# Transformer layer with paged stick-breaking attention, dilated attention and product-key experts

A Trainium2 kernel in raw Bass, and a series of changes to it. Each change is traced through the code, then its result is given.

The kernel runs one layer for 256 prompt tokens and 8 decode tokens: modulation and normalisation, projections, stick-breaking and dilated attention, an output projection, and a product-key expert layer. The sync queue loads constants, cache pages and window rows, while the Pool queue streams weight chunks and later gathers expert rows by index into the slots of `R`. The tensor engine multiplies into the banks of `ps`, and the scalar and vector engines empty those banks, evaluate the functions and choose the top 16 keys. All ordering is written by hand: an instruction raises a named semaphore, and the consumer waits for a count, which inside a loop is built from the loop index. The vector engine also waits on its own counts, through `step` and `Count`, before it uses buffers that its earlier instructions touched.

## The inputs

The reference program's inputs, by name, type and shape:

~~~text
x_prompt: float32 [1, 256, 1024]
x_sample: float32 [8, 1, 1024]
cache_sb_k: float32 [1, 160, 128, 8, 64]
cache_sb_v: float32 [1, 160, 128, 8, 64]
cache_dil_k: float32 [1, 8, 2048, 8, 64]
cache_dil_v: float32 [1, 8, 2048, 8, 64]
page_table: int32 [8, 16]
c_prompt: float32 [1, 1024]
c_sample: float32 [8, 1024]
w_ada: float32 [1, 1024, 6144]
b_ada: float32 [1, 6144]
norm_mix: float32 [1, 1024]
w_in: float32 [1, 1024, 3072]
sb_bias: float32 [1, 8]
norm_out_sb: float32 [1, 512]
norm_out_dil: float32 [1, 512]
w_out: float32 [1, 1024, 1024]
norm_ffn: float32 [1, 1024]
w_peer_q: float32 [1, 1024, 2048]
peer_sub_keys: float32 [1, 8, 2, 128, 128]
peer_u: float32 [1, 16384, 1024]
peer_v: float32 [1, 16384, 1024]
norm_final: float32 [1024]
~~~

## The kernel

This version passes the check below. Parts that the changes do not touch are left out, as marked.

~~~python
from contextlib import ExitStack
import numpy as np
import concourse.bass as bass
from concourse import mybir
F32 = mybir.dt.float32
I32 = mybir.dt.int32
U32 = mybir.dt.uint32
ALU = mybir.AluOpType
ACT = mybir.ActivationFunctionType
AX = mybir.AxisListType.X
P = 128
D = 1024
KC = D // P
SEQ = 256
NB = 8
NTOK = SEQ + NB
HD = 64
NH = 8
DG = NH * HD
NPG = 16
PAST = NPG * P
WC = 256
WSLOTS = 4
ADA_CH, QKV_CH, OUT_CH, PQ_CH = 6 * D // WC, 6 * DG // WC, D // WC, 2 * D // WC
QA, KA, VA, QB_, KB_, VB_ = (DG * n for n in range(6))
KVP = 2
KVS = 4
CPB = NPG // KVP
TOPK = 16
NKEY = 128
NSLOT = 8
DIL_ROWS = 96
EPS = 1e-6
SCALE = HD ** -0.5
LOWEST = -3.0e38
MASKED = -1.0e30
_CONST = {}
# ... lines 38 to 42 left out
NCONST = _at
def constants():
    c = np.zeros((P, NCONST), np.float32)
    def put(name, a):
        at, n = _CONST[name]
        c[:a.shape[0], at:at + n] = a.reshape(a.shape[0], n)
# ... lines 49 to 53 left out
    def count(d):
        d = np.asarray(d)
        return sum(((d >= 0) & (d <= w) & (d % s == 0)).astype(np.float32) for w, s in ((128, 1), (512, 4), (2048, 16)))
    cnt = np.concatenate([count(p - f), count(P + p - f), count(p - f)], 1)
    put("cnt", cnt)
# ... lines 59 to 64 left out
    scnt = np.tile(count(np.concatenate([P - np.arange(P), mid, long])), (NB * NH, 1))
    put("scnt", scnt)
    put("sbias", np.where(scnt > 0, 0.0, MASKED).astype(np.float32))
    inv = np.float32(500000.0) ** (-np.arange(8, dtype=np.float32) / np.float32(8))
    pos = np.concatenate([np.arange(SEQ), np.full(P, PAST)]).astype(np.float32)
    ang = (pos[:, None] * inv[None, :]).astype(np.float32)
    rope = np.concatenate([np.cos(ang), np.sin(ang)], 1).reshape(3, P, 16).transpose(1, 0, 2)
    put("rope", np.ascontiguousarray(rope).astype(np.float32))
    put("hmask", (np.arange(NH)[:, None] == (np.arange(DG) // HD)[None, :]).astype(np.float32))
    put("unit8", np.tile(np.eye(8, dtype=np.float32).reshape(1, 64), (P, 1)))
    put("iota", np.tile(np.arange(TOPK, dtype=np.float32), (P, 1)))
    return c
class Count:
    def __init__(self, sem, base=0):
        self.sem, self.base, self.n = sem, base, 0
    def inc(self, instruction):
        instruction.then_inc(self.sem, 1)
        self.n += 1
    def value(self):
        return self.base + self.n
    def wait(self, eng):
        eng.wait_ge(self.sem, self.value())
def build(nc, A):
    ctx = ExitStack()
    with ctx:
        def sb(name, shape, dt=F32):
            return ctx.enter_context(nc.sbuf_tensor(name, shape, dt))
        def sem(name):
            return ctx.enter_context(nc.semaphore(name))
        const = sb("const", [P, NCONST])
        def cst(name):
            at, n = _CONST[name]
            return const[:, at:at + n]
        ident, tri, ones, later = cst("ident"), cst("tri"), cst("ones"), cst("later")
        m_rows = sb("m_rows", [9, 4, D])
        m_all = sb("m_all", [P, 4, D])
        x = sb("x", [P, 3, D])
        H = sb("H", [P, 3, D])
        HT = sb("HT", [P, KC * NTOK])
        QKV = sb("QKV", [P, 3, 6 * DG])
        R = sb("R", [P, NSLOT, 2 * D])
        Z = sb("Z", [P, 3, NPG * NB * NH])
# ... lines 107 to 114 left out
        gcol = sb("gcol", [P, KC])
        pages = sb("pages", [1, NB * NPG], I32)
        stat = sb("stat", [P, 32])
        ast = sb("ast", [P, 2, NPG, NH])
        selst = sb("selst", [NH, 2, NB])
        msk = sb("msk", [NH, DG])
        gall = sb("gall", [P, 24, TOPK])
        idxf = sb("idxf", [P, 24, TOPK])
        idx = sb("idx", [P, 24, TOPK], I32)
        idst = sb("idst", [P, 2, TOPK], I32)
        gst = sb("gst", [P, TOPK])
        dots = sb("dots", [P, TOPK])
        gel = sb("gel", [P, TOPK])
        wgt = sb("wgt", [P, TOPK])
# ... lines 129 to 131 left out
        W = [R[:, s, :].rearrange("p (c n) -> p c n", c=KC) for s in range(WSLOTS)]
        KV = [Rf[:, WSLOTS * 2048 + s * 1024:WSLOTS * 2048 + (s + 1) * 1024].rearrange("p (g n) -> p g n", g=KVP)
              for s in range(KVS)]
        DK = [R[:, WSLOTS + s, 0:3 * DG].rearrange("p (g n) -> p g n", g=3) for s in range(2)]
        subk = R[:, WSLOTS, :].rearrange("p (g n) -> p g n", g=16)
        QB = Rf[:, 6 * 2048:8 * 2048].rearrange("p (b n) -> p b n", b=NB)
# ... lines 138 to 147 left out
        S = Qf[:, 0:24 * 2 * NKEY].rearrange("p (i c n) -> p i c n", i=24, c=2)
# ... lines 149 to 156 left out
        tst = tsm[:, 200:204]
        tiu = [sb("tiu0", [P, TOPK], U32), sb("tiu1", [P, TOPK], U32)]
        ciu = sb("ciu", [P, TOPK], U32)
        cint = sb("cint", [P, 2, TOPK], U32)
        ps = ctx.enter_context(nc.psum_tensor("ps", [P, 8, 512], F32))
        names = """c_in x_in small_in w_used sel_ready ada_mm ada_ev bc_mm bc_ev cs_ready cT_mm cT_ev m1_ready
          h_ssq h_rt h_ready hT_mm hT_ev qkv_ev qb_mm qb_ev k_used rot_done new_out kv_out z_l z_abs z_suf
          z_s z_e zz_a dk_used qd_mm qd_ev dT_mm dm_ready de_ready dp_ready dU_mm pd_ev st_ready t_mm t_ev
          sc_mm s_l s_t s_L s_mm s_a s_e s_am o_mm o_ev d_zm d_e d_p d_tr d_pT d_o d_oe ast_ready v_used
          msk_ready oA_mm vd_used pdst_ready mskd_ready oB_mm mg_ready mg_mm mg_ev out_ev m2_ready bc2_mm
          bc2_ev pq_mm pq_ev score_mm score_ev top_done id_st g_st dot_done gel_done w_done diag_done
          e_used ff_ready f_rt y_ready y_out sidx_mm sidx_ready hb_mm sdot sgel swd sacc copied dve act
          kst dst sbs dis tks subk_in z_v topsm tope fin_in""".split()
        s = {n: sem(n) for n in names}
        w_ready = [sem(f"w_ready{n}") for n in range(WSLOTS)]
        k_ready = [sem(f"k_ready{n}") for n in range(KVS)]
        v_ready = [sem(f"v_ready{n}") for n in range(KVS)]
        dk_ready = [sem(f"dk_ready{n}") for n in range(2)]
        dv_ready = [sem(f"dv_ready{n}") for n in range(2)]
        e_ready = [sem(f"e_ready{n}") for n in range(NSLOT)]
        TP = [P, P, NB]
        DILS = ((0, P, bass.ds(PAST - P, P)), (1, DIL_ROWS, bass.ds(PAST - 512, DIL_ROWS, step=4)),
                (2, DIL_ROWS, bass.ds(0, DIL_ROWS, step=16)))
        block = ctx.enter_context(nc.Block())
        wait_value = {eng: eng.alloc_register("wait_value") for eng in (nc.vector, nc.tensor, nc.gpsimd)}
        def wait_apart(eng, semaphore, value):
            if not isinstance(value, int):
                eng.reg_mov(wait_value[eng], value)
                value = wait_value[eng]
            eng.wait_ge(s["c_in"], 64)
            eng.wait_ge(semaphore, value)
        @block.sync
        def _(sp):
            sp.dma_start(const[:, :], A["consts"]).then_inc(s["c_in"], 16)
            sp.dma_start(cwork[0], A["c9"]).then_inc(s["c_in"], 16)
            sp.dma_start(cwork[2], A["norm_mix"].to_broadcast([9, D])).then_inc(s["c_in"], 16)
            sp.dma_start(b24[:, :], A["b_ada"]).then_inc(s["c_in"], 16)
            for t in range(3):
                sp.dma_start(x[0:TP[t], t, :], A["x"][t * P:t * P + TP[t], :]).then_inc(s["x_in"], 16)
            sp.dma_start(nffn[:, :], A["norm_ffn"].to_broadcast([9, D])).then_inc(s["small_in"], 16)
            sp.dma_start(sbb[:, :], A["sb_bias"].to_broadcast([P, NH])).then_inc(s["small_in"], 16)
            sp.dma_start(gcol[:, :], A["g_out"]).then_inc(s["small_in"], 16)
            sp.dma_start(pages[:, :], A["pages"]).then_inc(s["small_in"], 16)
            sp.wait_ge(s["small_in"], 64)
            def page_chunk(b, c, cache, ready, waits):
                for sm, v in waits:
                    sp.wait_ge(sm, v)
                for g in range(KVP):
                    page = sp.value_load(pages[0:1, bass.ds(b * NPG + c * KVP + g, 1)], min_val=0, max_val=159)
                    sp.dma_start(KV[c % KVS][:, g, :],
                                 cache[bass.ds(page, 1)].rearrange("a p n -> (a p) n")).then_inc(ready[c % KVS], 16)
            def copy_window(b):
                for src, dst in ((A["dil_k"], A["dil_k_s"]), (A["dil_v"], A["dil_v_s"])):
                    n = (PAST - 1) * DG // 4
                    for q in range(4):
                        sp.dma_start(dst[bass.ds(b, 1), bass.ds(q * n, n)].rearrange("a (r n) -> (a r) n", r=P),
                                     src[bass.ds(b, 1), bass.ds(DG + q * n, n)].rearrange("a (r n) -> (a r) n", r=P)
                                     ).then_inc(s["copied"], 16)
# ... lines 215 to 229 left out
            def window_keys(b, slot, src, new, ready, waits):
                for sm, v in waits:
                    sp.wait_ge(sm, v)
                rows = src[bass.ds(b, 1), :].rearrange("a (r n) -> (a r) n", n=DG)
                for g, n, sel in DILS:
                    sp.dma_start(DK[slot][0:n, g, :], rows[sel, :]).then_inc(ready[slot], 16)
                sp.dma_start(DK[slot][DIL_ROWS:DIL_ROWS + 1, 1, :],
                             new[bass.ds(b, 1), (PAST - 1) * DG:]).then_inc(ready[slot], 16)
# ... lines 238 to 267 left out
            sp.wait_ge(s["y_out"], 48)
        @block.gpsimd
        def _(pool):
            rounds = (ADA_CH + QKV_CH + OUT_CH + PQ_CH) // WSLOTS
            for k in range(WSLOTS):
                pool.dma_start(R[:, k, :], A["wts"][k]).then_inc(w_ready[k], 16)
            with pool.Fori(1, rounds) as r:
                for k in range(WSLOTS):
                    pool.wait_ge(s["w_used"], r * WSLOTS + (k - WSLOTS + 1))
                    pool.dma_start(R[:, k, :], A["wts"][bass.ds(r * WSLOTS + k, 1)].rearrange("a p n -> (a p) n")
                                   ).then_inc(w_ready[k], 16)
            def head_rows(i, par, first):
                pool.wait_ge(s["top_done"], i + 1)
                pool.tensor_copy(idst[:, par, :], idx[:, bass.ds(i, 1), :].rearrange("p a n -> p (a n)")
                                 ).then_inc(s["id_st"], 1)
                wait_apart(pool, s["id_st"], i + 1)
                for k in range(TOPK):
                    if not (first and k < NSLOT):
                        wait_apart(pool, s["e_used"], i * TOPK + (k - NSLOT + 1))
                    pool.indirect_dma_start(
                        out=R[:, k % NSLOT, :], out_offset=None, in_=A["uv"],
                        in_offset=bass.IndirectOffsetOnAxis(ap=idst[:, par, k:k + 1], axis=0),
                    ).then_inc(e_ready[k % NSLOT], 16)
            head_rows(0, 0, True)
            head_rows(1, 1, False)
            with pool.Fori(1, NH) as i:
                head_rows(i * 2, 0, False)
                head_rows(i * 2 + 1, 1, False)
            pool.wait_ge(s["sidx_ready"], 1)
            for b in range(NB):
                pool.wait_ge(s["e_used"], 2 * NH * TOPK - NSLOT + b + 1)
                pool.indirect_dma_start(
                    out=R[:, b, :], out_offset=None, in_=A["uv"],
                    in_offset=bass.IndirectOffsetOnAxis(ap=idx[:, 0, b:b + 1], axis=0),
                ).then_inc(e_ready[b], 16)
        @block.tensor
        def _(pe):
            def w_round(r, k):
                pe.wait_ge(w_ready[k], r * 16 + 16)
            pe.wait_ge(s["c_in"], 64)
            pe.wait_ge(s["cs_ready"], 1)
            for c in range(KC):
# ... lines 310 to 312 left out
            def ada(first, sel, n):
                with pe.Fori(0, n) as r:
                    for k in range(WSLOTS):
                        w_round(r + first, k)
                        pe.wait_ge(s["sel_ready"], (r + sel) * WSLOTS + (k + 1))
                        out = ps[0:9, k % 2, 0:WC]
                        for c in range(KC):
                            last = pe.matmul(out, cT[:, c, :], W[k][:, c, :], start=(c == 0), stop=False)
                        last.then_inc(s["w_used"], 1)
                        pe.matmul(out, bsel[:, k % 2, :], b24[:, :], start=False, stop=True).then_inc(s["ada_mm"], 1)
            def spread_rows(order, ready, value, mm, ev):
                pe.wait_ge(ready, value)
                n = 0
                for slot in order:
                    for h in range(2):
                        if n >= 4:
                            pe.wait_ge(ev, n - 3)
                        pe.matmul(ps[:, 4 + n % 4, :], ident[0:9, 8:9].to_broadcast([9, P]),
                                  m_rows[:, slot, h * 512:(h + 1) * 512], start=True, stop=True).then_inc(mm, 1)
                        n += 1
            def turn(n0, ready, mm, ev):
                for t in range(3):
# ... lines 335 to 341 left out
                    else:
# ... lines 343 to 345 left out
                        last.then_inc(mm, 1)
            def project(base, r, k, ev, wait_ev):
                w_round(base // WSLOTS + r, k)
                if wait_ev is not None:
                    pe.wait_ge(ev, wait_ev)
                for t in range(3):
                    out = ps[0:TP[t], 2 * (k % 2) + t // 2, (t % 2) * WC:(t % 2 + 1) * WC]
                    for c in range(KC):
                        last = pe.matmul(out, hT[:, c, t * P:t * P + TP[t]], W[k][:, c, :],
                                         start=(c == 0), stop=(c == KC - 1))
                    if t == 2:
                        last.then_inc(s["w_used"], 1)
# ... lines 358 to 375 left out
            pe.wait_ge(s["qb_ev"], NB)
            pe.wait_ge(s["z_suf"], 1)
            for half in range(2):
                c = slice(half * 512, (half + 1) * 512)
# ... lines 380 to 399 left out
            def turn_pair(i):
                pe.wait_ge(s["st_ready"], i + 1)
                for n, st in enumerate((stq, stk)):
                    for t in range(2):
                        last = pe.transpose(ps[:, 0, (2 * n + t) * P:(2 * n + t + 1) * P], st[:, t, :], ident)
                last.then_inc(s["t_mm"], 1)
                pe.wait_ge(s["t_ev"], i + 1)
            with pe.Fori(0, NH // 2) as g:
# ... lines 408 to 414 left out
                for j in range(2):
                    L = aw[1][:, j, :]
# ... lines 417 to 430 left out
            with pe.Fori(0, NH // 2) as g:
                turn_pair(g + 4)
                for j in range(2):
                    f = slice(64 * j, 64 * j + 64)
                    pe.matmul(ps[:, 1 + j, 0:128], qk[f, 0:128], qk[f, 256:384], start=True, stop=True)
                    last = pe.matmul(ps[:, 1 + j, 128:384], qk[f, 128:256], qk[f, 256:512], start=True, stop=True)
# ... lines 437 to 446 left out
                    pe.matmul(o0, pT[:, j, 0:128], v[0], start=True, stop=True)
                    pe.matmul(o1, pT[:, j, 128:256], v[0], start=True, stop=False)
                    last = pe.matmul(o1, pT[:, j, 256:384], v[1], start=False, stop=True)
                last.then_inc(s["d_o"], 1)
                pe.wait_ge(s["d_oe"], g + 1)
            def add_row(bank, sel, first):
                return pe.matmul(ps[0:NB, bank, :], sel, msk[:, :], start=first, stop=True, skip_group_check=True)
            def pages_pv(i, j, first):
                pe.wait_ge(s["ast_ready"], i + 1)
                for c in range(CPB):
                    pe.wait_ge(v_ready[c % KVS], (i * 2 + (c // KVS + 1)) * 32)
                    for g in range(KVP):
                        last = pe.matmul(ps[0:NH, 6 + j, :], ast[:, j, c * KVP + g, :], KV[c % KVS][:, g, :],
                                         start=(c + g == 0), stop=(c * KVP + g == NPG - 1))
                    last.then_inc(s["v_used"], 1)
                wait_apart(pe, s["msk_ready"], i + 1)
                add_row(3, selst[:, j, :], first).then_inc(s["oA_mm"], 1)
            pages_pv(0, 0, True)
            pages_pv(1, 1, False)
            with pe.Fori(1, NB // 2) as i:
                pages_pv(i * 2, 0, False)
                pages_pv(i * 2 + 1, 1, False)
            def window_pv(i, j, first, value):
                pe.wait_ge(s["pdst_ready"], i + 1)
                pe.wait_ge(dv_ready[j], value)
                for g, n in ((0, P), (1, DIL_ROWS + 1), (2, DIL_ROWS)):
                    last = pe.matmul(ps[0:NH, 6 + j, :], ast[0:n, j, g, :], DK[j][0:n, g, :],
                                     start=(g == 0), stop=(g == 2))
                last.then_inc(s["vd_used"], 1)
                wait_apart(pe, s["mskd_ready"], i + 1)
                add_row(4, selst[:, j, :], first).then_inc(s["oB_mm"], 1)
            window_pv(0, 0, True, 64)
            window_pv(1, 1, False, 64)
            with pe.Fori(1, NB // 2) as i:
                window_pv(i * 2, 0, False, i * 64 + 64)
                window_pv(i * 2 + 1, 1, False, i * 64 + 64)
            spread_rows((2, 3, 0, 1), s["m2_ready"], 1, s["bc2_mm"], s["bc2_ev"])
            pe.wait_ge(s["bc2_ev"], 8)
            turn(0, s["mg_ready"], s["mg_mm"], s["mg_ev"])
            pe.wait_ge(s["mg_ev"], 5)
            for k in range(WSLOTS):
                project(ADA_CH + QKV_CH, 0, k, s["out_ev"], k - 1 if k >= 2 else None)
            pe.wait_ge(s["out_ev"], OUT_CH)
            turn(3, s["h_ready"], s["hT_mm"], s["hT_ev"])
            pe.wait_ge(s["hT_ev"], 10)
            pe.wait_ge(s["subk_in"], 16)
            base = ADA_CH + QKV_CH + OUT_CH
            def query_group(r, k, j, first):
                m = r * 8 + (2 * k + j)
                if j == 0:
                    w_round(base // WSLOTS + r, k)
                if not (first and 2 * k + j < 2):
                    pe.wait_ge(s["pq_ev"], m - 1)
                for c in range(KC):
                    last = pe.matmul(ps[:, j, 0:NTOK], W[k][:, c, j * P:(j + 1) * P], hT[:, c, :],
                                     start=(c == 0), stop=(c == KC - 1))
                last.then_inc(s["w_used"] if j else s["pq_mm"], 1)
            def score_group(r, k, j, first):
                m = r * 8 + (2 * k + j)
                pe.wait_ge(s["pq_ev"], m + 1)
                if not (first and 2 * k + j < 2):
                    pe.wait_ge(s["score_ev"], m - 1)
                for t in range(3):
                    last = pe.matmul(ps[0:TP[t], 2 + j, t * P:(t + 1) * P], eq[:, j, t * P:t * P + TP[t]],
                                     subk[:, bass.ds(m, 1), :].rearrange("p a n -> p (a n)"), start=True, stop=True)
                last.then_inc(s["score_mm"], 1)
            def pq_round(r, first):
                for k in range(WSLOTS):
                    for j in range(2):
                        query_group(r, k, j, first)
                    for j in range(2):
                        score_group(r, k, j, first)
# ... lines 519 to 522 left out
            def experts(t, banks):
                for q in range(2):
                    pe.matmul(ps[:, banks + q, :], zeroP, H[:, t, q * 512:(q + 1) * 512], start=True, stop=False,
                              skip_group_check=True)
                with pe.Fori(0, NH) as h:
                    for k in range(TOPK):
                        pe.wait_ge(s["diag_done"], h * TOPK + (t * 128 + k + 1))
                        for q in range(2):
                            last = pe.matmul(ps[:, banks + q, :], diag[:, k % 4, :],
                                             R[:, k % NSLOT, D + q * 512:D + (q + 1) * 512],
                                             start=False, stop=False, skip_group_check=True)
                        last.then_inc(s["e_used"], 1)
            zeroP = tw[:, 2048:2048 + P]
            pe.wait_ge(s["z_v"], 1)
# ... lines 537 to 557 left out
        def _(act):
            act.wait_ge(s["c_in"], 64)
            act.activation(cwork[1], cwork[0], ACT.Exp, scale=-1.0).then_inc(s["act"], 1)
            act.wait_ge(s["cT_mm"], 1)
            act.activation(cT[:, :, :], ps[:, 7, 0:72].rearrange("p (c n) -> p c n", c=KC), ACT.Copy
                           ).then_inc(s["cT_ev"], 1)
            def stage_sel(a, k):
                act.activation(bsel[:, k % 2, :], ident[0:ADA_CH, bass.ds(a, 1)].to_broadcast([ADA_CH, 9]), ACT.Copy
                               ).then_inc(s["sel_ready"], 1)
            def ada_ev(sel, n, slot0):
                with act.Fori(0, n) as r:
                    for k in range(WSLOTS):
                        a = (r + sel) * WSLOTS + k
                        act.wait_ge(s["ada_mm"], a + 1)
                        act.activation(m_rows[:, bass.ds(r + slot0, 1), k * WC:(k + 1) * WC].rearrange("p a n -> p (a n)"),
                                       ps[0:9, k % 2, 0:WC], ACT.Copy).then_inc(s["ada_ev"], 1)
                        stage_sel(a + 2, k)
# ... lines 575 to 577 left out
            def spread_ev(order, mm, ev):
                for n, slot in enumerate(q for q in order for _ in range(2)):
                    act.wait_ge(mm, n + 1)
                    act.activation(m_all[:, slot, (n % 2) * 512:(n % 2 + 1) * 512], ps[:, 4 + n % 4, :], ACT.Copy
                                   ).then_inc(ev, 1)
# ... lines 583 to 585 left out
            def turn_ev(n0, mm, ev):
                for n in range(5):
                    act.wait_ge(mm, n0 + n + 1)
                    if n < 4:
                        t, half = divmod(n, 2)
                        act.activation(hT[:, 4 * half:4 * half + 4, t * P:(t + 1) * P],
                                       ps[:, n, :].rearrange("p (c n) -> p c n", c=4), ACT.Copy).then_inc(ev, 1)
                    else:
                        act.activation(hT[:, :, SEQ:NTOK], ps[:, 4, 0:64].rearrange("p (c n) -> p c n", c=KC), ACT.Copy
                                       ).then_inc(ev, 1)
            turn_ev(0, s["hT_mm"], s["hT_ev"])
            def qkv_ev(r, k):
                n = r * WSLOTS + k
                act.wait_ge(s["w_used"], n + (8 + 1))
                act.activation(QKV[:, 0:2, bass.ds(n * WC, WC)],
                               ps[:, 2 * (k % 2), :].rearrange("p (t n) -> p t n", t=2), ACT.Copy)
                act.activation(QKV[0:NB, 2, bass.ds(n * WC, WC)], ps[0:NB, 2 * (k % 2) + 1, 0:WC], ACT.Copy
                               ).then_inc(s["qkv_ev"], 1)
            for k in range(WSLOTS):
                qkv_ev(0, k)
            def queries_ev(mm, ev):
                for b in range(NB):
                    act.wait_ge(mm, b + 1)
                    act.activation(QB[:, b, :], ps[:, 4 + b % 4, :], ACT.Copy).then_inc(ev, 1)
# ... lines 610 to 617 left out
            steps.inc(act.activation(zt, z1, ACT.Abs))
            steps.wait(act)
            steps.inc(act.activation(zt, zt, ACT.Exp, scale=-1.0))
            steps.wait(act)
            steps.inc(act.activation(zt, zt, ACT.Ln, bias=1.0))
            act.wait_ge(s["z_e"], 1)
# ... lines 624 to 629 left out
            def stage_pair(i, g, colq, colk):
                act.activation(stq, QKV[:, 0:2, bass.ds(colq + g * P, P)], ACT.Copy)
                act.activation(stk, QKV[:, 0:2, bass.ds(colk + g * P, P)], ACT.Copy).then_inc(s["st_ready"], 1)
                act.wait_ge(s["t_mm"], i + 1)
                act.activation(qk, ps[:, 0, :], ACT.Copy).then_inc(s["t_ev"], 1)
            act.wait_ge(s["rot_done"], 1)
            with act.Fori(0, NH // 2) as g:
# ... lines 637 to 639 left out
                st.inc(act.activation(aw[1], aw[0], ACT.Abs))
                st.wait(act)
                st.inc(act.activation(aw[1], aw[1], ACT.Exp, scale=-1.0))
                st.wait(act)
                st.inc(act.activation(aw[1], aw[1], ACT.Ln, bias=1.0))
                act.wait_ge(s["s_a"], g * 2 + 2)
# ... lines 646 to 656 left out
            def stage_b(i, j, first, src, ready, used):
                if not first:
                    act.wait_ge(used, i - 1)
                act.activation(ast[:, j, 0:src.shape[1], :], src[:, :, bass.ds(i * NH, NH)], ACT.Copy)
                act.activation(selst[:, j, :], cst("unit8")[0:NH, bass.ds(i * NB, NB)], ACT.Copy).then_inc(ready, 1)
# ... lines 662 to 701 left out
            def top_exp(i):
                act.wait_ge(s["topsm"], i + 1)
                act.activation(ctop_e, ctop_d, ACT.Exp).then_inc(s["tope"], 1)
            def weights(i):
# ... lines 706 to 709 left out
                for k in range(0, TOPK, 2):
                    act.wait_ge(s["dot_done"], i * TOPK + (k + 2))
                    act.activation(gel[:, k:k + 2], dots[:, k:k + 2], ACT.Gelu_apprx_tanh).then_inc(s["gel_done"], 1)
                    act.wait_ge(s["gel_done"], i * (TOPK // 2) + (k // 2 + 1))
                    for q in range(2):
                        last = act.activation(wgt[:, k + q:k + q + 1], gel[:, k + q:k + q + 1], ACT.Copy,
                                              scale=gst[:, k + q:k + q + 1])
                    last.then_inc(s["w_done"], 1)
                    act.wait_ge(s["w_done"], i * (TOPK // 2) + (k // 2 + 1))
                    for q in range(2):
                        yield k + q
            def head_weights(i, first):
                for k in weights(i):
                    if not (first and k < 4):
                        act.wait_ge(s["e_used"], i * TOPK + (k - 3))
                    act.activation(diag[:, k % 4, :], ident, ACT.Copy, scale=wgt[:, k:k + 1]).then_inc(s["diag_done"], 1)
            def final_root(t):
                act.wait_ge(s["ff_ready"], t + 2)
                act.activation(stat[0:TP[t], 17:18], stat[0:TP[t], 16:17], ACT.Sqrt).then_inc(s["f_rt"], 1)
# ... lines 729 to 746 left out
        def _(dve):
            ch = Count(s["dve"])
            def step(ins):
                ch.inc(ins)
                ch.wait(dve)
            dve.wait_ge(s["act"], 1)
            dve.wait_ge(s["c_in"], 64)
            step(dve.tensor_scalar(cwork[1], cwork[1], 1.0, None, ALU.add))
            step(dve.reciprocal(cwork[1], cwork[1]))
# ... lines 756 to 759 left out
            def sums(n):
                for t in range(3):
                    last = dve.tensor_tensor_reduce(H[0:TP[t], t, :], x[0:TP[t], t, :], x[0:TP[t], t, :], 1.0, 0.0,
                                                    ALU.mult, ALU.add, stat[0:TP[t], t:t + 1])
                step(last)
                dve.tensor_scalar(stat[:, 0:3], stat[:, 0:3], 1.0 / D, EPS, ALU.mult, ALU.add).then_inc(s["h_ssq"], 1)
                dve.wait_ge(s["h_rt"], n)
                step(dve.reciprocal(stat[:, 0:3], stat[:, 4:7]))
            def modulate(scale, shift):
                for t in range(3):
                    n = TP[t]
                    a, b = (m_all[:, scale, :], m_all[:, shift, :]) if t < 2 else (m_rows[0:NB, scale, :], m_rows[0:NB, shift, :])
                    step(dve.scalar_tensor_tensor(H[0:n, t, :], x[0:n, t, :], stat[0:n, t:t + 1], a, ALU.mult, ALU.mult))
                    dve.tensor_tensor(H[0:n, t, :], H[0:n, t, :], b, ALU.add).then_inc(s["h_ready"], 1)
# ... lines 774 to 780 left out
            with dve.Fori(0, NB) as b:
                kc = Count(s["kst"], b * CPB)
                for c in range(CPB):
# ... lines 784 to 786 left out
                    kc.inc(dve.tensor_tensor(kv, kv, q, ALU.mult))
                    kc.wait(dve)
                    dve.tensor_reduce(z4[:, c * KVP:(c + 1) * KVP, bass.ds(b, 1), :].rearrange("p g a h -> p g (a h)"),
                                      kv.rearrange("p g (h d) -> p g h d", h=NH), AX, ALU.add).then_inc(s["k_used"], 1)
# ... lines 791 to 798 left out
                for out, a, b in ((r[0], x1, cos), (r[1], x2, sin), (r[2], x2, cos), (r[3], x1, sin)):
                    last = dve.tensor_tensor(out, a, b, ALU.mult)
                step(last)
                dve.tensor_tensor(x1, r[0], r[1], ALU.subtract)
                step(dve.tensor_tensor(x2, r[2], r[3], ALU.add))
            dve.tensor_copy(stat[:, 31:32], stat[:, 31:32]).then_inc(s["rot_done"], 1)
            dve.wait_ge(s["k_used"], NB * CPB)
            dve.wait_ge(s["small_in"], 64)
            zv = z1.rearrange("p (n h) -> p n h", h=NH)
            dve.wait_ge(s["dve"], ch.n)
            dve.scalar_tensor_tensor(zv, zv, SCALE, sbb[:, :].rearrange("p (a h) -> p a h", a=1).to_broadcast([P, P, NH]),
                                     ALU.mult, ALU.add).then_inc(s["z_l"], 1)
            dve.wait_ge(s["z_abs"], 3)
            dve.wait_ge(s["z_l"], 1)
            step(dve.scalar_tensor_tensor(zl, z1, 0.0, zt, ALU.max, ALU.add))
            step(dve.memset(zt[:, 960:1024], 0.0))
            for g in range(NPG - 2, -1, -1):
                nxt = slice((g + 1) * 64, (g + 2) * 64)
                ins = dve.tensor_tensor(zt[:, g * 64:(g + 1) * 64], zl[:, nxt], zt[:, nxt], ALU.add)
                if g:
                    step(ins)
            ins.then_inc(s["z_suf"], 1)
            dve.wait_ge(s["z_s"], 1)
            dve.tensor_tensor(Z[:, 0, :].rearrange("p (a n) -> p a n", a=2), Z[:, 0, :].rearrange("p (a n) -> p a n", a=2),
                              ps[:, 4:6, :], ALU.subtract).then_inc(s["z_e"], 1)
            dve.wait_ge(s["qd_ev"], NB)
            with dve.Fori(0, NB // 2) as i:
                for j in range(2):
                    dve.wait_ge(dk_ready[j], i * 64 + 64)
                    kv = DK[j]
                    kc = Count(s["dst"], i * 2 + j)
                    kc.inc(dve.tensor_tensor(kv, kv, QB[:, bass.ds(i * 2 + j, 1), :].to_broadcast([P, 3, DG]), ALU.mult))
                    kc.wait(dve)
                    dve.tensor_reduce(zd[:, :, bass.ds(i * (2 * NH) + j * NH, NH)],
                                      kv.rearrange("p g (h d) -> p g h d", h=NH), AX, ALU.add).then_inc(s["dk_used"], 1)
            dve.wait_ge(s["dT_mm"], 1)
            step(dve.tensor_tensor(zrow[:, :], ps[0:64, 6, 0:384], cst("sbias")[0:64, :], ALU.add))
# ... lines 836 to 842 left out
            def both(a):
                return a.rearrange("p j (n k) -> p j n k", n=3)[:, :, bass.ds(0, 2, step=2), :]
            lat = later.rearrange("p (a b k) -> p a b k", a=1, b=1).to_broadcast([P, 2, 2, P])
            with dve.Fori(0, NH // 2) as g:
# ... lines 847 to 853 left out
                c.inc(dve.scalar_tensor_tensor(aw[1], aw[0], 0.0, aw[1], ALU.max, ALU.add))
                c.wait(dve)
                dve.tensor_tensor(both(aw[1]), both(aw[1]), lat, ALU.mult).then_inc(s["s_L"], 1)
                dve.wait_ge(s["s_mm"], g + 1)
# ... lines 858 to 865 left out
            with dve.Fori(0, NH // 2) as g:
# ... lines 867 to 870 left out
                c.inc(last)
                c.wait(dve)
                for j in range(2):
                    dve.tensor_reduce(stat[:, 24 + 2 * j:25 + 2 * j], aw[0][:, j, 0:128], AX, ALU.max)
                    last = dve.tensor_reduce(stat[:, 25 + 2 * j:26 + 2 * j], aw[0][:, j, 128:384], AX, ALU.max)
                c.inc(last)
                c.wait(dve)
                dve.tensor_scalar(stat[:, 20:24], stat[:, 24:28], -SCALE, None, ALU.mult).then_inc(s["d_zm"], 1)
                dve.wait_ge(s["d_e"], g + 1)
# ... lines 880 to 885 left out
                c.inc(dve.reciprocal(stat[:, 24:28], stat[:, 24:28]))
                c.wait(dve)
                dve.wait_ge(s["d_o"], g + 1)
                for j in range(2):
# ... lines 890 to 895 left out
                def block_rows(i, j, first):
                    dve.wait_ge(mm, i * per + per)
                    if not first:
                        dve.wait_ge(used, i)
                    dve.tensor_tensor(msk[:, :], ps[0:NH, 6 + j, :], cst("hmask")[0:NH, :], ALU.mult).then_inc(ready, 1)
# ... lines 901 to 936 left out
                                      ps[:, n, :].rearrange("p (c n) -> p c n", c=4),
                                      gcol[:, 4 * half:4 * half + 4].rearrange("p (c a) -> p c a", a=1).to_broadcast([P, 4, P]),
                                      ALU.mult).then_inc(s["mg_ev"], 1)
                else:
                    dve.tensor_tensor(hT[:, :, SEQ:NTOK], ps[:, 4, 0:64].rearrange("p (c n) -> p c n", c=KC),
                                      gcol[:, :].rearrange("p (c a) -> p c a", a=1).to_broadcast([P, KC, NB]),
                                      ALU.mult).then_inc(s["mg_ev"], 1)
            dve.wait_ge(s["kv_out"], 160)
            dve.wait_ge(s["new_out"], 32)
            step(dve.memset(S[:, 16:24, :, :].rearrange("p a b n -> p (a b n)"), 0.0))
            dve.memset(tw[:, 2048:2048 + P], 0.0).then_inc(s["z_v"], 1)
            dve.wait_ge(s["bc2_ev"], 8)
            for k in range(OUT_CH):
                c = slice(k * WC, (k + 1) * WC)
                dve.wait_ge(s["w_used"], ADA_CH + QKV_CH + k + 1)
                if k:
                    dve.wait_ge(s["out_ev"], k)
                g1 = m_all[:, 2:3, c].to_broadcast([P, 2, WC])
                tmp = tw[:, 0:512].rearrange("p (t n) -> p t n", t=2)
                dve.tensor_tensor(tmp, ps[:, 2 * (k % 2), :].rearrange("p (t n) -> p t n", t=2), g1, ALU.mult)
                step(dve.tensor_tensor(tw[0:NB, 512:768], ps[0:NB, 2 * (k % 2) + 1, 0:WC], m_rows[0:NB, 2, c], ALU.mult))
                dve.tensor_tensor(x[:, 0:2, c], x[:, 0:2, c], tmp, ALU.add)
                dve.tensor_tensor(x[0:NB, 2, c], x[0:NB, 2, c], tw[0:NB, 512:768], ALU.add).then_inc(s["out_ev"], 1)
            dve.wait_ge(s["out_ev"], OUT_CH)
            sums(2)
            modulate(0, 3)
            def top16(tk, vals, where, row, spare):
                wait_apart(dve, tk.sem, tk.value())
                tk.inc(dve.max(vals[:, 0:8], row))
                wait_apart(dve, tk.sem, tk.value())
                dve.max_index(where[:, 0:8], vals[:, 0:8], row)
                tk.inc(dve.match_replace(spare, vals[:, 0:8], row, LOWEST))
                wait_apart(dve, tk.sem, tk.value())
                tk.inc(dve.max(vals[:, 8:16], spare))
                wait_apart(dve, tk.sem, tk.value())
                tk.inc(dve.max_index(where[:, 8:16], vals[:, 8:16], spare))
            def grid(a):
                return a.rearrange("p (k j) -> p k j", k=TOPK)
            def along(a, dim):
                if dim == 1:
                    return a.rearrange("p (k j) -> p k j", j=1).to_broadcast([P, TOPK, TOPK])
                return a.rearrange("p (k j) -> p k j", k=1).to_broadcast([P, TOPK, TOPK])
            TOPSTEPS = 22
            def choose(i):
                tk = Count(s["tks"], i * TOPSTEPS)
                tk.inc(dve.tensor_copy(sc, S[:, bass.ds(i, 1), :, :].rearrange("p a c n -> p (a c n)")))
                for c in range(2):
                    top16(tk, tv[c], tiu[c], sc[:, c * NKEY:(c + 1) * NKEY], rep[:, c * NKEY:(c + 1) * NKEY])
                tk.wait(dve)
                for c in range(2):
                    last = dve.tensor_copy(tif[c], tiu[c][:, :])
                tk.inc(dve.tensor_tensor(grid(cand), along(tv[0], 1), along(tv[1], 2), ALU.add))
                top16(tk, cv, ciu, cand, crep)
                tk.wait(dve)
                dve.tensor_scalar(ctop_d, cv, cv[:, 0:1], None, ALU.subtract).then_inc(s["topsm"], 1)
                dve.tensor_scalar(cint[:, 0, :], ciu[:, :], 4, None, ALU.logical_shift_right)
                tk.inc(dve.tensor_scalar(cint[:, 1, :], ciu[:, :], 15, None, ALU.bitwise_and))
                tk.wait(dve)
                dve.tensor_copy(row_f, cint[:, 0, :])
                tk.inc(dve.tensor_copy(col_f, cint[:, 1, :]))
                tk.wait(dve)
                for want, o in ((row_f, oh), (col_f, oh2)):
                    last = dve.tensor_tensor(grid(o), along(want, 1), along(cst("iota"), 2), ALU.is_equal)
                tk.inc(last)
                tk.wait(dve)
                for c, o in ((0, oh), (1, oh2)):
                    last = dve.tensor_tensor(grid(o), grid(o), along(tif[c], 2), ALU.mult)
                tk.inc(last)
                tk.wait(dve)
                dve.tensor_reduce(e1f, grid(oh), AX, ALU.add)
                tk.inc(dve.tensor_reduce(e2f, grid(oh2), AX, ALU.add))
                tk.wait(dve)
                ef = idxf[:, bass.ds(i, 1), :].rearrange("p a n -> p (a n)")
                tk.inc(dve.scalar_tensor_tensor(ef, e1f, float(NKEY), e2f, ALU.mult, ALU.add))
                tk.wait(dve)
                dve.tensor_copy(idx[:, bass.ds(i, 1), :].rearrange("p a n -> p (a n)"), ef)
                dve.wait_ge(s["tope"], i + 1)
                tk.inc(dve.tensor_reduce(tst[:, 0:1], ctop_e, AX, ALU.add))
                tk.wait(dve)
                tk.inc(dve.reciprocal(tst[:, 1:2], tst[:, 0:1]))
                tk.wait(dve)
                dve.tensor_scalar(gall[:, bass.ds(i, 1), :].rearrange("p a n -> p (a n)"), ctop_e, tst[:, 1:2], None,
                                  ALU.mult).then_inc(s["top_done"], 1)
                assert tk.n == TOPSTEPS, tk.n
            def dot_rows(i, t):
                for k in range(TOPK):
                    dve.wait_ge(e_ready[k % NSLOT], i * 32 + 16 * (k // NSLOT + 1))
                    u = R[:, k % NSLOT, 0:D]
                    dve.tensor_tensor_reduce(u, u, H[:, t, :], 1.0, 0.0, ALU.mult, ALU.add, dots[:, k:k + 1]
                                             ).then_inc(s["dot_done"], 1)
            def finish(t, bank, acc, value, gate):
                n = TP[t]
                dve.wait_ge(acc, value)
                dve.wait_ge(s["fin_in"], 16)
                a = ps[0:n, bank:bank + 2, :]
# ... lines 1032 to 1072 left out
_OUTS = [("y_p", (SEQ, D), (1, SEQ, D)), ("y_s", (NB, D), (NB, 1, D)),
# ... lines 1074 to 1077 left out
def kernel(**inputs):
# ... lines 1079 to 1081 left out
    def chunks(w):
        return w.reshape(KC, P, -1, WC).transpose(2, 1, 0, 3).reshape(-1, P, KC * WC)
# ... lines 1084 to 1105 left out
    A = {k: nc.dram_tensor("in_" + k, v.shape, mybir.dt.from_np(v.dtype), kind="ExternalInput").ap()
         for k, v in arrays.items()}
    for name, shape, _ in _OUTS:
        A[name] = nc.dram_tensor("out_" + name, shape, F32, kind="ExternalOutput").ap()
# ... lines 1110 to 1113 left out
~~~

## The check

Each version is built for the chip and then run in the instruction-level simulator with its race detector on. The run must end, and the outputs must be finite and agree with the reference within bounds. A version can fail by a data race (a PSUM bank conflict among them), a semaphore race, a deadlock, NaN or inf, wrong values, a read of memory that it has not written, or a refusal by the build. The simulator fills memory that was never written with NaN and refuses most reads of bytes that still belong to an earlier tile.

## Change 1, to the kernel above

~~~diff
--- before.py
+++ after.py
@@ -280,10 +280,10 @@
                 pool.wait_ge(s["top_done"], i + 1)
                 pool.tensor_copy(idst[:, par, :], idx[:, bass.ds(i, 1), :].rearrange("p a n -> p (a n)")
                                  ).then_inc(s["id_st"], 1)
-                wait_apart(pool, s["id_st"], i + 1)
+                pool.wait_ge(s["id_st"], i + 1)
                 for k in range(TOPK):
                     if not (first and k < NSLOT):
-                        wait_apart(pool, s["e_used"], i * TOPK + (k - NSLOT + 1))
+                        pool.wait_ge(s["e_used"], i * TOPK + (k - NSLOT + 1))
                     pool.indirect_dma_start(
                         out=R[:, k % NSLOT, :], out_offset=None, in_=A["uv"],
                         in_offset=bass.IndirectOffsetOnAxis(ap=idst[:, par, k:k + 1], axis=0),
~~~

In `head_rows`, the two `wait_apart` calls become plain `pool.wait_ge` calls on `id_st` and `e_used`, which drops the register move and the repeated wait on `c_in`. Two things are to be checked: whether each gather reads `idst` only after the `tensor_copy` into it has completed, and whether each gather into a slot of `R` starts only after the matmuls on that slot's previous rows.

`head_rows` is called 16 times, with `i` from 0 to 15, and each call issues one `pool.tensor_copy` into `idst[:, par, :]` with `.then_inc(s["id_st"], 1)`. The count `i + 1` is reached only by that call's own copy, and its 16 gathers follow the wait. The Trainium skill's GPSIMD page says that consecutive Pool instructions are no barrier between the cores, whereas a wait on the producer's completion semaphore is; the plain wait is exactly that. `c_in` guarded nothing that these gathers read.

Gather `k` of call `i` is number 16i + k and fills slot `k % NSLOT`, whose previous rows came from number 16i + k - 8. `experts` raises `e_used` once per row, on the row's last matmul, so the count 16i + k - 7 means that row 16i + k - 8 has been consumed. The first eight gathers have no earlier expert rows. Call `i` ends with a wait for 16i + 8, which covers every gather of call `i - 1`, so the half of `idst` that call `i + 1` rewrites is free.

Verdict: it passes the check.

Result: the version passed the check.

## Change 2, on top of change 1

~~~diff
--- before.py
+++ after.py
@@ -80,10 +80,8 @@
     def inc(self, instruction):
         instruction.then_inc(self.sem, 1)
         self.n += 1
-    def value(self):
-        return self.base + self.n
     def wait(self, eng):
-        eng.wait_ge(self.sem, self.value())
+        eng.wait_ge(self.sem, self.base + self.n)
 def build(nc, A):
     ctx = ExitStack()
     with ctx:
@@ -178,13 +176,6 @@
         DILS = ((0, P, bass.ds(PAST - P, P)), (1, DIL_ROWS, bass.ds(PAST - 512, DIL_ROWS, step=4)),
                 (2, DIL_ROWS, bass.ds(0, DIL_ROWS, step=16)))
         block = ctx.enter_context(nc.Block())
-        wait_value = {eng: eng.alloc_register("wait_value") for eng in (nc.vector, nc.tensor, nc.gpsimd)}
-        def wait_apart(eng, semaphore, value):
-            if not isinstance(value, int):
-                eng.reg_mov(wait_value[eng], value)
-                value = wait_value[eng]
-            eng.wait_ge(s["c_in"], 64)
-            eng.wait_ge(semaphore, value)
         @block.sync
         def _(sp):
             sp.dma_start(const[:, :], A["consts"]).then_inc(s["c_in"], 16)
@@ -459,7 +450,7 @@
                         last = pe.matmul(ps[0:NH, 6 + j, :], ast[:, j, c * KVP + g, :], KV[c % KVS][:, g, :],
                                          start=(c + g == 0), stop=(c * KVP + g == NPG - 1))
                     last.then_inc(s["v_used"], 1)
-                wait_apart(pe, s["msk_ready"], i + 1)
+                pe.wait_ge(s["msk_ready"], i + 1)
                 add_row(3, selst[:, j, :], first).then_inc(s["oA_mm"], 1)
             pages_pv(0, 0, True)
             pages_pv(1, 1, False)
@@ -473,7 +464,7 @@
                     last = pe.matmul(ps[0:NH, 6 + j, :], ast[0:n, j, g, :], DK[j][0:n, g, :],
                                      start=(g == 0), stop=(g == 2))
                 last.then_inc(s["vd_used"], 1)
-                wait_apart(pe, s["mskd_ready"], i + 1)
+                pe.wait_ge(s["mskd_ready"], i + 1)
                 add_row(4, selst[:, j, :], first).then_inc(s["oB_mm"], 1)
             window_pv(0, 0, True, 64)
             window_pv(1, 1, False, 64)
@@ -949,8 +940,6 @@
             for k in range(OUT_CH):
                 c = slice(k * WC, (k + 1) * WC)
                 dve.wait_ge(s["w_used"], ADA_CH + QKV_CH + k + 1)
-                if k:
-                    dve.wait_ge(s["out_ev"], k)
                 g1 = m_all[:, 2:3, c].to_broadcast([P, 2, WC])
                 tmp = tw[:, 0:512].rearrange("p (t n) -> p t n", t=2)
                 dve.tensor_tensor(tmp, ps[:, 2 * (k % 2), :].rearrange("p (t n) -> p t n", t=2), g1, ALU.mult)
@@ -961,14 +950,13 @@
             sums(2)
             modulate(0, 3)
             def top16(tk, vals, where, row, spare):
-                wait_apart(dve, tk.sem, tk.value())
                 tk.inc(dve.max(vals[:, 0:8], row))
-                wait_apart(dve, tk.sem, tk.value())
+                tk.wait(dve)
                 dve.max_index(where[:, 0:8], vals[:, 0:8], row)
                 tk.inc(dve.match_replace(spare, vals[:, 0:8], row, LOWEST))
-                wait_apart(dve, tk.sem, tk.value())
+                tk.wait(dve)
                 tk.inc(dve.max(vals[:, 8:16], spare))
-                wait_apart(dve, tk.sem, tk.value())
+                tk.wait(dve)
                 tk.inc(dve.max_index(where[:, 8:16], vals[:, 8:16], spare))
             def grid(a):
                 return a.rearrange("p (k j) -> p k j", k=TOPK)
@@ -980,12 +968,14 @@
             def choose(i):
                 tk = Count(s["tks"], i * TOPSTEPS)
                 tk.inc(dve.tensor_copy(sc, S[:, bass.ds(i, 1), :, :].rearrange("p a c n -> p (a c n)")))
+                tk.wait(dve)
                 for c in range(2):
                     top16(tk, tv[c], tiu[c], sc[:, c * NKEY:(c + 1) * NKEY], rep[:, c * NKEY:(c + 1) * NKEY])
                 tk.wait(dve)
                 for c in range(2):
                     last = dve.tensor_copy(tif[c], tiu[c][:, :])
                 tk.inc(dve.tensor_tensor(grid(cand), along(tv[0], 1), along(tv[1], 2), ALU.add))
+                tk.wait(dve)
                 top16(tk, cv, ciu, cand, crep)
                 tk.wait(dve)
                 dve.tensor_scalar(ctop_d, cv, cv[:, 0:1], None, ALU.subtract).then_inc(s["topsm"], 1)
~~~

The change removes `wait_apart`, uses plain waits instead, moves the opening wait of `top16` into `choose`, and drops the `out_ev` wait at the top of the `OUT_CH` loop. Two things are to be checked: whether `sc` and `cand` are complete before `dve.max` reads them, and whether each round writes `tmp` and `tw[0:NB, 512:768]` only after the previous round's additions have read them.

The `tensor_copy` into `sc` is the first counted step of `choose`, and the added `tk.wait(dve)` asks for `tks` at 22i + 1. Two `top16` calls add four increments each, the sum into `cand` is the tenth, and the next added wait asks for 22i + 10 before the third call. Both buffers are complete before a `dve.max` reads them.

In the `OUT_CH` loop the two products of a round write `tmp` and `tw[0:NB, 512:768]`, and `step` waits for them. Two additions then read these buffers; only the second carries an increment, on `out_ev`, and no wait on it is left inside the loop.

Round 1 opens with `w_used` at 24 + 12 + 1 + 1 = 38. `project` raises that for k = 1 with `None` as its `out_ev` wait, so the count does not depend on round 0's additions. Round 1's first product may therefore write `tmp` before round 0's addition into `x[:, 0:2, c]` has finished reading it. Between these two vector instructions queue position gives issue order only, and this is a data race on `tmp`.

Verdict: it fails with a data race.

Result: the version failed with a data race.

~~~text
RaceCondition: Single-core race (core 0)
WRITE(QKV) without proper synchronization with prior op READ(QKV) which is DVE instruction #369, but this WRITE is only synchronized with DVE instructions through #368.
Prior Instruction I-4982 : DVE TensorTensor wait:S[dve]>=39 out=[dt.float32@x_set:[[3072, 128], [1024, 2], [1, 256]]] in=[dt.float32@x_set:[[3072, 128], [1024, 2], [1, 256]], dt.float32@QKV_set+6144:[[9216, 128], [1, 512]]] op=AluOpType.add 
Current Instruction I-4985 : DVE TensorTensor wait:S[w_used]>=38 out=[dt.float32@QKV_set+6144:[[9216, 128], [1, 512]]] in=[dt.float32@ps_set+1024:[[4096, 128], [1, 512]], dt.float32@m_all_set+2304:[[4096, 128], [0, 2], [1, 256]]] op=AluOpType.mult 
~~~

## Change 3, to the kernel above

~~~diff
--- before.py
+++ after.py
@@ -473,7 +473,7 @@
                     last = pe.matmul(ps[0:NH, 6 + j, :], ast[0:n, j, g, :], DK[j][0:n, g, :],
                                      start=(g == 0), stop=(g == 2))
                 last.then_inc(s["vd_used"], 1)
-                wait_apart(pe, s["mskd_ready"], i + 1)
+                pe.wait_ge(s["mskd_ready"], i + 1)
                 add_row(4, selst[:, j, :], first).then_inc(s["oB_mm"], 1)
             window_pv(0, 0, True, 64)
             window_pv(1, 1, False, 64)
@@ -811,13 +811,11 @@
             dve.wait_ge(s["z_abs"], 3)
             dve.wait_ge(s["z_l"], 1)
             step(dve.scalar_tensor_tensor(zl, z1, 0.0, zt, ALU.max, ALU.add))
-            step(dve.memset(zt[:, 960:1024], 0.0))
-            for g in range(NPG - 2, -1, -1):
-                nxt = slice((g + 1) * 64, (g + 2) * 64)
-                ins = dve.tensor_tensor(zt[:, g * 64:(g + 1) * 64], zl[:, nxt], zt[:, nxt], ALU.add)
-                if g:
-                    step(ins)
-            ins.then_inc(s["z_suf"], 1)
+            step(dve.tensor_copy(zt[:, 960:1024], zl[:, 960:1024]))
+            for g in range(NPG - 2, 0, -1):
+                step(dve.tensor_tensor(zt[:, g * 64:(g + 1) * 64], zl[:, g * 64:(g + 1) * 64],
+                                       zt[:, (g + 1) * 64:(g + 2) * 64], ALU.add))
+            dve.tensor_copy(stat[:, 31:32], stat[:, 31:32]).then_inc(s["z_suf"], 1)
             dve.wait_ge(s["z_s"], 1)
             dve.tensor_tensor(Z[:, 0, :].rearrange("p (a n) -> p a n", a=2), Z[:, 0, :].rearrange("p (a n) -> p a n", a=2),
                               ps[:, 4:6, :], ALU.subtract).then_inc(s["z_e"], 1)
~~~

The change makes the `mskd_ready` wait in `window_pv` a plain `wait_ge`, and rewrites the running sum over page blocks in `zt` along with the instruction that raises `z_suf`. Two things are to be checked: whether each 64-column block of `zt` holds the sum that the matmuls behind `z_suf` require, and whether `add_row` reads `msk` only after the vector engine has written that row's product.

A page takes 64 columns, so `zl` and `zt` have blocks 0 to 15. In the removed lines block 15 of `zt` is zero and block g is `zl` summed over blocks g + 1 to 15. In the new lines block 15 is a copy of `zl`, block g sums blocks g to 15, and `range(NPG - 2, 0, -1)` stops at 1. Block 0 keeps what the scalar engine's `ACT.Ln` left in `zt`.

The tensor engine's code behind `z_suf` is not in the diff and still takes 512-column halves; after `z_s` the vector engine still subtracts `ps[:, 4:6, :]` from `Z[:, 0, :]`. Blocks 1 to 15 now carry their own `zl` besides the later pages. `zl` is max(z, 0) + ln(1 + exp(-|z|)), positive in exact arithmetic, so the excess is no rounding.

For `msk`, each row's product in `block_rows` carries one increment, and `pe.wait_ge(s["mskd_ready"], i + 1)` keeps the semaphore and the count, so that place holds. The decode tokens' page scores are wrong, and `y_s` with them.

Verdict: it gives wrong values.

Result: the version gave wrong values.

~~~text
output 0 (1, 256, 1024): relative error 1.641e-05 (under 2e-2 is asked for); farthest at (0, 29, 404): -3.1540846824645996 for -3.152383327484131
output 1 (8, 1, 1024): relative error 9.718e-01 (under 2e-2 is asked for); farthest at (4, 0, 465): -7.4317755699157715 for 10.264071464538574
output 2 (1, 1, 256, 8, 64): relative error 2.475e-06 (under 2e-2 is asked for); farthest at (0, 0, 147, 7, 46): 11.853214263916016 for 11.85329532623291
output 3 (1, 1, 256, 8, 64): relative error 2.493e-06 (under 2e-2 is asked for); farthest at (0, 0, 102, 3, 56): -13.854935646057129 for -13.855018615722656
output 4 (1, 1, 256, 8, 64): relative error 2.469e-06 (under 2e-2 is asked for); farthest at (0, 0, 102, 5, 20): 11.518546104431152 for 11.518624305725098
[cut]
~~~

## Change 4, to the kernel above

~~~diff
--- before.py
+++ after.py
@@ -949,8 +949,6 @@
             for k in range(OUT_CH):
                 c = slice(k * WC, (k + 1) * WC)
                 dve.wait_ge(s["w_used"], ADA_CH + QKV_CH + k + 1)
-                if k:
-                    dve.wait_ge(s["out_ev"], k)
                 g1 = m_all[:, 2:3, c].to_broadcast([P, 2, WC])
                 tmp = tw[:, 0:512].rearrange("p (t n) -> p t n", t=2)
                 dve.tensor_tensor(tmp, ps[:, 2 * (k % 2), :].rearrange("p (t n) -> p t n", t=2), g1, ALU.mult)
~~~

The change removes the vector engine's wait on `out_ev` at the start of each later round of the `OUT_CH` loop. Two things are to be checked: whether `project` refills a bank of `ps` only after the products that read it are done, and whether each round's products overwrite `tmp` and `tw[0:NB, 512:768]` only after the previous round's additions into `x` have read them.

`project` puts chunk k of the output projection into banks `2 * (k % 2)` and the next one, so chunks 0 and 2 share banks 0 and 1, and chunks 1 and 3 share banks 2 and 3. For k of 2 and 3 it waits for `out_ev` at `k - 1`. That count comes from the additions of round k - 2, which are issued after `step` has waited for the products that read the banks. The refill is ordered.

Inside a round the additions into `x` read `tmp` and `tw[0:NB, 512:768]`. Round 1 then waits only for `w_used` at 24 + 12 + 1 + 1 = 38, and the tensor engine reaches that with `None` as its `out_ev` wait. Round 1's product into `tmp` follows with no wait on round 0's additions. By the Trainium skill's VectorE page a held instruction starts only when every earlier Vector instruction has finished, and one that is not held starts earlier; here all operands start at partition 0 and none is a pointer scalar, so nothing holds the product. Its write to `tmp` races with the first addition's read.

Verdict: it fails with a data race.

Result: the version failed with a data race.

~~~text
RaceCondition: Single-core race (core 0)
WRITE(QKV) without proper synchronization with prior op READ(QKV) which is DVE instruction #369, but this WRITE is only synchronized with DVE instructions through #368.
Prior Instruction I-5088 : DVE TensorTensor wait:S[dve]>=39 out=[dt.float32@x_set:[[3072, 128], [1024, 2], [1, 256]]] in=[dt.float32@x_set:[[3072, 128], [1024, 2], [1, 256]], dt.float32@QKV_set+6144:[[9216, 128], [1, 512]]] op=AluOpType.add 
Current Instruction I-5091 : DVE TensorTensor wait:S[w_used]>=38 out=[dt.float32@QKV_set+6144:[[9216, 128], [1, 512]]] in=[dt.float32@ps_set+1024:[[4096, 128], [1, 512]], dt.float32@m_all_set+2304:[[4096, 128], [0, 2], [1, 256]]] op=AluOpType.mult 
~~~

## Change 5, to the kernel above

~~~diff
--- before.py
+++ after.py
@@ -961,14 +961,13 @@
             sums(2)
             modulate(0, 3)
             def top16(tk, vals, where, row, spare):
-                wait_apart(dve, tk.sem, tk.value())
                 tk.inc(dve.max(vals[:, 0:8], row))
-                wait_apart(dve, tk.sem, tk.value())
+                tk.wait(dve)
                 dve.max_index(where[:, 0:8], vals[:, 0:8], row)
                 tk.inc(dve.match_replace(spare, vals[:, 0:8], row, LOWEST))
-                wait_apart(dve, tk.sem, tk.value())
+                tk.wait(dve)
                 tk.inc(dve.max(vals[:, 8:16], spare))
-                wait_apart(dve, tk.sem, tk.value())
+                tk.wait(dve)
                 tk.inc(dve.max_index(where[:, 8:16], vals[:, 8:16], spare))
             def grid(a):
                 return a.rearrange("p (k j) -> p k j", k=TOPK)
~~~

In `top16`, the wait before the first `dve.max` is removed and the other three `wait_apart` calls become `tk.wait(dve)`, while `choose` stays as it was. Two things are to be checked: whether the `tensor_copy` into `sc` is complete before the first `dve.max` reads it, and whether the sum written to `cand` is complete before the `dve.max` of the last `top16` call reads it.

`choose` counts its steps in `tks` from a base of 22i. The `tensor_copy` into `sc` raises the count to 22i + 1, and the next statement enters the `for c in range(2)` loop and calls `top16`. There the first instruction is now `tk.inc(dve.max(vals[:, 0:8], row))`, with `row` the first 128 columns of `sc`. The earliest wait, `tk.wait(dve)` for 22i + 2, stands behind that `dve.max`. Nothing between the writer of `sc` and its reader waits for 22i + 1.

Both instructions run on the vector engine, but the Trainium skill's VectorE page states that the DRAIN does not make a same-engine read-after-write safe without a semaphore. The first `dve.max` can read `sc` before the copy has landed, which is a data race.

The sum into `cand` has the same gap. It is step 10, and `top16(tk, cv, ciu, cand, crep)` then starts with a `dve.max` on `cand` and no wait. This second fault lies nine steps later in `choose`, so the read of `sc` is met first.

Verdict: it fails with a data race.

Result: the version failed with a data race.

~~~text
RaceCondition: Single-core race (core 0)
READ(QKV) without proper synchronization with prior op WRITE(QKV) which is DVE instruction #397, but this READ is only synchronized with DVE instructions through #396.
Prior Instruction I-5130 : DVE TensorCopy wait:S[score_ev]>=16 out=[dt.float32@QKV_set+6144:[[9216, 128], [1, 256]]] in=[dt.float32@QKV_set:[[9216, 128], [1, 256]]]  update:S[tks]++1
Current Instruction I-5131 : DVE Max out=[dt.float32@QKV_set+7680:[[9216, 128], [1, 8]]] in=[dt.float32@QKV_set+6144:[[9216, 128], [1, 128]]]  update:S[tks]++1
~~~
